# A change to a kernel

A Trainium2 kernel in raw Bass. Each change is traced through the code before it is run; then its result is given, and at the end why.

## The inputs

From the reference program:

~~~python
D_MODEL = 1024
BATCH = 1
SEQ = 512
DEPTH = 2
HEAD_DIM = 64
H_A = D_MODEL // HEAD_DIM
KV_A = 4
G_A = H_A // KV_A
WINDOW_A = 128
BLOCK_A = 128
H_B = D_MODEL // HEAD_DIM
DILATED_GROUPS = ((128, 1), (512, 4), (2048, 16))
N_GROUPS_B = len(DILATED_GROUPS)
BLOCK_B = 64
D_FF = -(-8 * D_MODEL // (3 * 256)) * 256
RMS_EPS = 1e-6
NEG = -1e30
DEPTH_2 = 1
CTX_LEN = 256
GRID_W = 64
H_M = 8
D_HM = 64
W_M = H_M * D_HM
H_R = 8
D_HR = 64
W_R = H_R * D_HR
MIX_W = W_M + W_R
W_LORA = 64
A_LORA = 64
G_LORA = 128
CONV_K = 3
CONV_CH = 2 * W_M + 3 * W_R
SECTION_WIDTHS = (W_M, W_M, W_R, W_R, W_R, W_M, W_M, 4 * H_M, W_LORA, W_LORA, A_LORA, G_LORA)
IN_COLS = sum(SECTION_WIDTHS)
SPLIT_POINTS = tuple(int(v) for v in np.cumsum(SECTION_WIDTHS)[:-1])
CHUNK = 64
N_GROUPS = 4
E_PER_GROUP = 8
N_EXPERTS = N_GROUPS * E_PER_GROUP
TOP_K_IN_GROUP = 2
D_EXPERT = 512
MOE_BLOCK = 256
ALPHA = (2.0 * DEPTH_2) ** 0.25
BETA = (8.0 * DEPTH_2) ** -0.25
DECAY_SCALE = math.exp(-0.5)
def setup_inputs(seed=0):
    out = dict(first_inputs(seed))
    for name, value in second_inputs(seed + 1).items():
        if name != "x":
            out[name + "_2"] = value
    return out
def setup_inputs(seed=0):
    import zlib
    import numpy as np
    out = dict(_drawn_inputs(seed))
    spreads = {}
    factors = {'norm_mix': 3.337,
     'sink_a': 21.344,
     'ctx_2': 3.955,
     'c_ctx_2': 3.542,
     'm_bias_i_2': 14.157,
     'm_bias_f_2': 2.698,
     'm_norm_w_2': 4.641,
     'r_kk_2': 138.409,
     'r_ka_2': 3.158,
     'r_norm_w_2': 4.119,
     'r_norm_b_2': 19.394,
     'ln2_b_2': 2.823,
     'rt_g_b_2': 19.681,
     'rt_e_b_2': 14.563}
    for name, (base, spread) in spreads.items():
        noise = np.random.default_rng([zlib.crc32(name.encode()), seed]).standard_normal(out[name].shape)
        drawn = base * np.exp(spread * noise) if base else spread * noise
        out[name] = jnp.asarray(drawn.astype(out[name].dtype))
    for name, factor in factors.items():
        out[name] = (out[name] * factor).astype(out[name].dtype)
    return out
~~~

## The kernel

This version passes the check below. Parts that the changes do not touch are left out, as marked.

~~~python
from contextlib import ExitStack
import numpy as np
import concourse.bass as bass
from concourse import mybir
F32 = mybir.dt.float32
F32R = mybir.dt.float32r
U32 = mybir.dt.uint32
ALU = mybir.AluOpType
ACT = mybir.ActivationFunctionType
AX = mybir.AxisListType
P = 128
D = 1024
DC = D // P
T = 512
TT = T // P
DH = 64
# ... lines 17 to 53 left out
    def end(self, units, ahead=0):
# ... lines 55 to 62 left out
    def feed(self, sp, units, ahead=RING, first=0):
# ... lines 64 to 69 left out
        whole = last // RING
# ... lines 71 to 79 left out
    whole = count // step if count // step >= least else 0
# ... lines 81 to 93 left out
    def semaphores(self, name, names):
        fresh = [self.nc.alloc_semaphore(f"{name}_{n}") for n in names]
        if self.retired:
            self.nc.clear_and_free_semaphores(self.retired)
        self.retired = fresh
        return fresh
# ... lines 100 to 179 left out
        def sb(n, shape, dt=F32):
            return ctx.enter_context(nc.sbuf_tensor(f"{name}_{n}", shape, dt))
        hidden = sb("hidden_hi", [P, FC, T], F32R), sb("hidden_lo", [P, FC, T], F32R)
        silu, whole = sb("silu", [P, 2, T]), sb("whole", [P, 2, T])
# ... lines 184 to 188 left out
        sq = Squares(c, x, squares_of, (squares, added_up))
        gate_done, silu_ready, whole_ready, hidden_hi_ready, hidden_ready, down_done, added = normed.use(rest)
        bank = c.bank
# ... lines 192 to 298 left out
        self.c, self.src, self.parts, self.rows, self.scale, self.shift, self.kept = c, src, parts, rows, scale, shift, kept
# ... lines 300 to 317 left out
    def center(self, dve):
        dve.wait_ge(self.summed, 1)
        dve.tensor_scalar(self.rows[:, 0, :], self.c.bank[7][:, 0:CTX], 1.0 / D, None, ALU.mult).then_inc(self.mean_ready, 1)
        dve.wait_ge(self.mean_ready, 1)
        for k in range(DC):
            dve.tensor_tensor(self.src[:, k, :], self.src[:, k, :], self.rows[:, 0, :], ALU.subtract).then_inc(self.centered, 1)
# ... lines 324 to 358 left out
        sq = Squares(c, x, ctx.enter_context(nc.sbuf_tensor(f"{name}_squares", [P, 2, T], F32)), (squared, added_up))
        bank = c.bank
# ... lines 361 to 440 left out
    bank = c.bank
# ... lines 442 to 445 left out
        chunk_done, copied, v_done, v_copied, scale_loaded, constants_loaded = normed.use(fresh)
# ... lines 447 to 533 left out
        def sb(n, shape):
            return ctx.enter_context(nc.sbuf_tensor(f"ada_{n}", shape, F32))
        self.c, self.w, self.cond, self.bias, self.mod, self.mod1 = c, w, cond, bias, mod, mod1
        self.n_out = 6 * DC
        self.groups = U_ADA // 2
        self.spread, self.pick, self.rows = sb("spread", [P, DC, ADA_WIDE]), sb("pick", [P, ADA_WIDE]), sb("rows", [P, self.n_out * P])
# ... lines 540 to 559 left out
        rows = self.rows[:, :].rearrange("p (m q i) -> p q m i", q=ADA_TILES, i=ADA_WIDE)
# ... lines 561 to 579 left out
def attention_stage(nc, c, w, items, name, sink, project=None, modulation=None):
    N = len(items)
# ... lines 582 to 586 left out
    with ExitStack() as ctx:
        def sb(n, shape):
            return ctx.enter_context(nc.sbuf_tensor(f"{name}_{n}", shape, F32))
# ... lines 590 to 602 left out
        pairs = project.pairs if project else 0
# ... lines 604 to 617 left out
        with nc.Block() as block:
# ... lines 619 to 746 left out
            def _(act):
# ... lines 748 to 751 left out
                for i in range(N + LAG):
                    if i < N:
                        it = items[i]
                        act.wait_ge(negtop_ready, i + 1)
                        for half in HALVES:
                            act.activation(prob[:, i % SB, half, 0:it.keys], prob[:, i % SB, half, 0:it.keys], ACT.Exp,
                                           bias=negtop[:, i, half:half + 1], accum_out=den[:, i, half:half + 1]).then_inc(prob_ready, 1)
# ... lines 759 to 781 left out
        rows = [slice(half * DH, (half + 1) * DH) for half in range(2)]
# ... lines 783 to 791 left out
def attention_b_items(qk, v, dist, o):
    items = []
    for m in range(DC):
        heads = [2 * m, 2 * m + 1]
        rows = [slice(half * DH, (half + 1) * DH) for half in range(2)]
        cols = [slice(h * DH, (h + 1) * DH) for h in heads]
# ... lines 798 to 808 left out
class ProjectB:
    chunks, pairs, units = 6, DC, U_QK_B * DC
    def __init__(self, c, h, qk, scale):
        self.c, self.h, self.qk, self.scale = c, h, qk, scale
    def copy(self, eng, w, pair, j, done, copied):
        n = pair * self.chunks + j
        if n % 2 == 0:
            eng.wait_ge(done, n // 2 + 1)
        else:
            eng.wait_ge(w.used, w.at + n // 2 + 1)
        src, dst, rstd = self.c.bank[7][:, :], self.qk[pair % 2][:, j, :], self.c.rstd[:, :]
        if j != 1:
            src, rstd = (v.rearrange("p (i r) -> p r i", r=4) for v in (src, rstd))
            dst = dst.rearrange("p (r i) -> p r i", r=4)
        if j % 2 == 0:
            eng.scalar_tensor_tensor(out=dst, in0=src, scalar=self.scale[:, pair:pair + 1], in1=rstd, op0=ALU.mult, op1=ALU.mult).then_inc(copied, 1)
        else:
            eng.tensor_tensor(dst, src, rstd, ALU.mult).then_inc(copied, 1)
def values_b_stage(nc, c, w, h, x, gain, v, dist, constants):
    with ExitStack() as ctx:
# ... lines 829 to 834 left out
        with nc.Block() as block:
# ... lines 836 to 870 left out
            def _(act):
# ... lines 872 to 875 left out
                for n in range(6):
# ... lines 877 to 882 left out
                    for t in range(2):
                        act.activation(v[:, n // 2, t, n % 2 * T:(n % 2 + 1) * T], c.bank[n % 2 * 4 + t][:, :], ACT.Copy,
                                       scale=columns(n, t)).then_inc(copied_act, 1)
# ... lines 886 to 897 left out
DM = 512
MC = DM // P
NH = 8
CTX = 256
TA = CTX + T
TAT = TA // P
# ... lines 904 to 906 left out
DECAY = float(np.exp(-0.5))
# ... lines 908 to 924 left out
        self.c, self.x, self.kept, self.h, self.scale, self.shift, self.pads, self.loads = c, x, kept, h, scale, shift, pads, loads
        self.z, self.sq = room[:, 0:DC, :], room[:, DC:DC + 2, :]
# ... lines 927 to 933 left out
        for to, of in self.loads:
# ... lines 935 to 999 left out
    def step(ins, wait=True):
# ... lines 1001 to 1007 left out
class Gates:
# ... lines 1009 to 1012 left out
        self.low, self.b, self.m, g.inter, self.reset = (buffer(n, i) for i, n in enumerate(("low", "bm", "m", "inter", "reset")))
        self.small = nc.alloc_sbuf_tensor_at("gates_small", [GR, 2, TAT], F32, offset=at + 4 * TA * 5)
        g.bm, g.rows = self.b, (self.low, self.reset, self.m)
    def use(self, semaphores):
        (self.dve_step, self.neg_ready, self.exp_ready, self.ln_ready, self.pre_ready, self.post_ready, self.turned, self.cleared) = semaphores
    def vector(self, dve):
        R = slice(0, GR)
        u, g, small = self.u, self.g, self.small
        low, m, b, reset = (x[R, :] for x in (self.low, self.m, self.b, self.reset))
        def tiles(x):
            return x.rearrange("p (j t) -> p j t", t=P)
# ... lines 1024 to 1047 left out
        for d in range(2):
            side = slice(SIDE[d], SIDE[d] + 8)
            end = 0 if d else P - 1
# ... lines 1051 to 1062 left out
        act.activation(b, b, ACT.Ln, bias=1.0).then_inc(self.ln_ready, 1)
# ... lines 1064 to 1074 left out
def project_in_stage(nc, c, w, h, u, pads, entry, gates, constants):
# ... lines 1076 to 1097 left out
    with nc.Block() as block:
# ... lines 1099 to 1114 left out
        def _(pe):
            entry.tensor(pe)
            for n, (kind, m) in enumerate(items):
# ... lines 1118 to 1123 left out
                wide = P // 2 if kind in ("la", "li", "lf") else P
# ... lines 1125 to 1188 left out
        def _(dve):
            entry.vector(dve)
            for m in range(CONV_CHUNKS):
# ... lines 1192 to 1196 left out
                def weight(dy, dx):
                    col = COLS["conv"] + (3 * dy + dx) * CONV_CHUNKS + m
# ... lines 1199 to 1224 left out
def gates_stage(nc, c, u, g, constants):
    cols_copied, spread, spread_copied, constants_loaded = c.semaphores("gates", ("cols_copied", "spread", "spread_copied", "constants_loaded"))
    with nc.Block() as block:
# ... lines 1228 to 1233 left out
        def _(pe):
            for d in range(2):
                for mm in range(MC):
# ... lines 1237 to 1240 left out
                    end = 0 if d else P - 1
# ... lines 1242 to 1254 left out
def mlstm_stage(nc, c, u, g, hsum):
    with ExitStack() as ctx:
        def sb(n, shape):
            return ctx.enter_context(nc.sbuf_tensor(f"ml_{n}", shape, F32))
# ... lines 1259 to 1273 left out
        with nc.Block() as block:
# ... lines 1275 to 1344 left out
            def _(dve):
# ... lines 1346 to 1360 left out
                def weigh(n):
                    for q in range(2):
                        i = first_of[n] + q
                        dve.wait_ge(exp_ready, i + 1)
# ... lines 1365 to 1371 left out
                for n, (d, p, t) in enumerate(steps):
                    following = shown[shown.index(n) + 1] if n in shown[:-1] else None
                    if p < TAT - 1:
# ... lines 1375 to 1378 left out
                        dve.tensor_tensor(kw[:, n % 2, :].rearrange("p (h e) -> p h e", e=DH),
                                          ktm[:, t, :].rearrange("p (h e) -> p h e", e=DH),
                                          wts.unsqueeze(2).broadcast_to([P, NH, DH]), ALU.mult).then_inc(kw_ready, 1)
# ... lines 1382 to 1388 left out
                    if t >= 2:
                        for q in range(2):
# ... lines 1391 to 1394 left out
                            dve.tensor_tensor(small[:, 0, i % 2, :], o[:, :, DH], g.cols[:, 2 * TAT + t, rows], ALU.max).then_inc(den_step, 1)
# ... lines 1396 to 1408 left out
                    if p < TAT - 1:
                        dve.wait_ge(gain_done, n + 1)
                        dve.tensor_tensor(state[:, d, :, :], state[:, d, :, :],
                                          g.decay[:, d, :, t:t + 1].broadcast_to([P, MC, DH + 1]), ALU.mult).then_inc(state_step, 1)
                        dve.wait_ge(state_step, 2 * n + 3)
                        dve.tensor_tensor(state[:, d, :, :], state[:, d, :, :],
# ... lines 1415 to 1428 stand in the diff
        small_at = c.ring_at + 4 * (RB * TAT * 4 * P + 3 * DM)
        edges = nc.alloc_sbuf_tensor_at("rp_edges", [P, 2, 2, MC, TAT], F32, offset=small_at)
        one_ka = nc.alloc_sbuf_tensor_at("rp_one_ka", [P, MC], F32, offset=small_at + 4 * 4 * MC * TAT)
        early = nc.alloc_sbuf_tensor_at("rp_early", [P, RB * TAT * 4 * P], F32, offset=c.ring_at)
        sq = early[:, 0:2 * TA].rearrange("p (i t) -> p i t", t=TA)
        rk = early[:, 2 * TA:2 * TA + 2 * T].rearrange("p (i t) -> p i t", t=T)
        grown = early[:, 2 * TA + 2 * T:2 * TA + 2 * T + MC * TA].rearrange("p (m t) -> p m t", t=TA)
# ... lines 1436 to 1458 stand in the diff
                for s in stored:
# ... lines 1460 to 1474 stand in the diff
                    else:
                        pe.wait_ge(padded, 1)
                    ms = slice(m * P, (m + 1) * P)
                    pe.matmul(c.wide[2][:, 0:T], lowrank[:, 1, ms], u.la[:, CTX:TA], start=True, stop=True)
                    pe.matmul(c.wide[2][:, T:TA], lowrank[:, 1, ms], u.la[:, 0:CTX], start=True, stop=True).then_inc(a_done, 1)
                def squares(m):
                    pe.wait_ge(sq_ready, m + 1)
                    rows = slice(32 * m, 32 * m + 32)
                    pe.matmul(c.wide[3][rows, 0:T], c.same[:, 48:80], sq[:, m % 2, CTX:TA], start=True, stop=True)
                    pe.matmul(c.wide[3][rows, T:TA], c.same[:, 48:80], sq[:, m % 2, 0:CTX], start=True, stop=True).then_inc(square_summed, 1)
                def spread_root(m):
                    pe.wait_ge(rn_ready, 1)
                    pe.wait_ge(heads_ready, 1)
                    if m >= 1:
                        pe.wait_ge(kh_ready, m)
                    pe.matmul(c.wide[3][:, 0:T], heads[:, m, :], rn[:, 0:T], start=True, stop=True)
                    pe.matmul(c.wide[3][:, T:TA], heads[:, m, :], rn[:, T:TA], start=True, stop=True).then_inc(spread, 1)
                def bonus(m):
                    pe.wait_ge(rk_ready, m + 1)
                    if m < 2:
                        pe.wait_ge(a_ready, MC)
                    else:
                        pe.wait_ge(bonus_ready, m - 1)
                    pe.matmul(c.bank[4 + m % 2][:, :], c.same[:, :], rk[:, m % 2, :], start=True, stop=True).then_inc(bonus_done, 1)
                def gate(m):
                    if m < 2:
                        pe.wait_ge(bonus_ready, m + 3)
                    else:
                        pe.wait_ge(g_ready, m - 1)
                    pe.matmul(c.bank[4 + m % 2][:, :], lowrank[:, 2, m * P:(m + 1) * P], u.lg[:, :], start=True, stop=True).then_inc(g_done, 1)
                def turn(t):
                    if t < 2:
                        pe.wait_ge(kh_ready, MC)
                    else:
                        pe.wait_ge(v_copied, t - 1)
# ... lines 1510 to 1582 stand in the diff
                        gate(2 * i - 2)
                        gate(2 * i - 1)
                    if i in (3, 4, 5):
                        values(2 * i - 6)
                        values(2 * i - 5)
                act.wait_ge(edge_ready, 2)
# ... lines 1589 to 1617 stand in the diff
                    dve.wait_ge(grown_ready, m + 1)
                    dve.tensor_tensor(r.kmod[:, m, :], grown[:, m, :], kk[:, m, :], ALU.mult).then_inc(kmod_ready, 1)
                    dve.wait_ge(kmod_ready, m + 1)
                    if m >= 2:
                        dve.wait_ge(bonus_done, m - 1)
                    dve.scalar_tensor_tensor(out=rk[:, m % 2, :], in0=rr[:, m, CTX:TA], scalar=col("r_bonus", m), in1=r.kmod[:, m, CTX:TA],
                                             op0=ALU.mult, op1=ALU.mult).then_inc(rk_ready, 1)
                def minus(m):
                    dve.wait_ge(kh_ready, m + 1)
                    dve.wait_ge(grown_ready, m + 1)
                    dve.scalar_tensor_tensor(out=r.a[:, m, :], in0=r.a[:, m, :], scalar=-1.0, in1=r.kh[:, m, :], op0=ALU.mult,
                                             op1=ALU.mult).then_inc(minus_ready, 1)
                def bonus(m):
                    dve.wait_ge(bonus_done, m + 1)
                    dve.tensor_tensor(r.bonus[:, m, :], c.bank[4 + m % 2][:, :], rv[:, m, CTX:TA], ALU.mult).then_inc(bonus_ready, 1)
                step = chain_of(dve, gain_step)
                def gain(d):
                    step(dve.tensor_tensor(f.gain[:, d, :, :], edges[:, d, 1, :, :], edges[:, d, 0, :, :], ALU.subtract))
                    pairs = list(zip(ORDER[d], ORDER[d][1:]))
                    for now, then in pairs:
                        add = dve.tensor_tensor(f.gain[:, d, :, now:now + 1], f.gain[:, d, :, now:now + 1], edges[:, d, 0, :, then:then + 1], ALU.add)
                        if (now, then) == pairs[-1]:
# ... lines 1640 to 1658 stand in the diff
                dve.reciprocal(rn[:, :], rn[:, :]).then_inc(rn_ready, 1)
                keys(0)
                norm(0)
# ... lines 1662 to 1672 left out
                bonus(2)
                minus(3)
                bonus(3)
# ... lines 1676 to 1696 stand in the diff
    with ExitStack() as ctx:
        def sb(n, shape, dt=F32):
            return ctx.enter_context(nc.sbuf_tensor(f"rw_{n}", shape, dt))
        both = range(2)
        G = [nc.alloc_sbuf_tensor_at("rw_G0", [P, 2, NH, 4 * P], F32, offset=room.ring_at), sb("G1", [P, 2, NH, 4 * P])]
        F = [nc.alloc_sbuf_tensor_at("rw_F0", [P, 2, MC, 4, P], F32, offset=room.x_at), sb("F1", [P, 2, MC, 4, P])]
# ... lines 1703 to 1705 left out
        tm = [sb(f"tm{d}", [P, 2, DM]) for d in both]
        base, U = [sb(f"base{d}", [P, NH, DH]) for d in both], [sb(f"U{d}", [P, NH, DH]) for d in both]
        baseT = [base[d][:, :, :].rearrange("p h e -> p (h e)").rearrange("p (m t) -> p m t", t=P) for d in both]
        S, S2 = [sb(f"S{d}", [P, MC, DH]) for d in both], [sb(f"S2{d}", [P, MC, DH]) for d in both]
        sq, st = base[0][:, :, :].rearrange("p h e -> p (h e)"), sb("st", [P, TT, 4, NH])
# ... lines 1711 to 1713 left out
        fresh = c.semaphores("rw", [f"{n}{d}" for n in names for d in both] + ["norm_step", "var_ready", "root_ready", "normed", "turned", "mixed", "masks_loaded",
# ... lines 1715 to 1719 left out
        norm_step, var_ready, root_ready, normed, turned, mixed_ready, masks_loaded, x_taken, rows_stored = fresh[2 * len(names):]
# ... lines 1721 to 1738 left out
        with nc.Block() as block:
            @block.sync
            def _(sp):
                for p in range(TAT):
# ... lines 1743 to 1746 left out
                    if p == 0:
                        for to, of in masks.loads:
                            sp.dma_start(to, of).then_inc(masks_loaded, 16)
                    if p == 2:
                        for to, of in stores:
                            sp.dma_start(to, of, allow_slow_non_contiguous=True).then_inc(rows_stored, 16)
                sp.wait_ge(rows_stored, 16 * len(stores))
            @block.gpsimd
            def _(pool):
                def fill(p, d):
# ... lines 1757 to 1759 left out
                    for y in (X, XT):
                        pool.tensor_copy(y[d][:, p % 2, :, :], masks.ident[:, :].unsqueeze(1).broadcast_to([P, NH, DH])).then_inc(filled[d], 1)
# ... lines 1762 to 1784 left out
            def _(pe):
# ... lines 1786 to 1797 left out
                def pairs(p, d, m):
# ... lines 1799 to 2128 left out
class HeadNorm:
    NAMES = ("hn_heads_ready", "hn_summed", "hn_centered", "hn_squared", "hn_square_summed", "hn_var_ready", "hn_root_ready", "hn_rstd_ready",
             "hn_gain_ready", "hn_spread", "hn_shift_ready", "hn_scaled", "hn_gained", "hn_mixed_ready", "x_back")
    def __init__(self, ctx, nc, c, mixed, g, bonus):
        self.c, self.g, self.bonus = c, g, bonus
        self.y = [mixed[:, MC + m, :] for m in range(MC)]
        self.sq, self.gain = (ctx.enter_context(nc.sbuf_tensor(f"hn_{n}", [P, MC, T], F32)) for n in ("sq", "gain"))
# ... lines 2136 to 2142 left out
    def col(self, name, m):
        return self.c.cols[:, COLS[name] + m:COLS[name] + m + 1]
# ... lines 2145 to 2218 left out
def route_stage(nc, c, w, o, x, kept, g, bonus, rows, hT, consts, loads, route, tokens):
    NR = E_GROUPS + EXPERTS
    rt, rt_bias, iota, earlier, pairs = consts
    with ExitStack() as ctx:
        def sb(n, shape, dt=F32):
            return ctx.enter_context(nc.sbuf_tensor(f"rt_{n}", shape, dt))
# ... lines 2225 to 2227 left out
        eg, sums, group = sb("eg", [P, TT, E_GROUPS]), sb("sums", [P, TT, 8]), sb("group", [P, TT])
        oh, pick, own = sb("oh", [P, TT, E_GROUPS]), sb("pick", [P, TT, E_GROUPS, E_EACH]), sb("own", [P, TT, E_EACH])
# ... lines 2230 to 2244 left out
        before, total = counts[:, 0:TT * EXPERTS], counts[:, TT * EXPERTS:]
        logits, SLOTS_AT = c.bank[2][:, 0:TT * NR], c.bank[1][:, 0:2 * P]
        TURN = c.wide[0], c.wide[2]
        with nc.Block() as block:
# ... lines 2249 to 2350 left out
            def _(dve):
# ... lines 2352 to 2354 left out
                for t in range(TT):
# ... lines 2356 to 2359 left out
                    for half in range(2):
                        cols = slice(half * T, (half + 1) * T)
# ... lines 2362 to 2420 left out
                def spread(v):
# ... lines 2422 to 2472 left out
        def sb(n, shape, dt=F32):
            return ctx.enter_context(nc.sbuf_tensor(f"ex_{n}", shape, dt))
        w_hi, w_lo = [sb(f"w_hi{i}", [P, UNIT], F32R) for i in range(RING)], [sb(f"w_lo{i}", [P, UNIT], F32R) for i in range(RING)]
        rows, results = route.tokens, sb("results", [P, 2, D])
# ... lines 2477 to 2681 left out
def tail_stage(nc, c, route, pair_rows, rows, rows_loaded, out):
    with ExitStack() as ctx:
        def sb(n, shape):
            return ctx.enter_context(nc.sbuf_tensor(f"tail_{n}", shape, F32))
        both, x = sb("both", [P, TT, 2, D]), route.normed
# ... lines 2687 to 2689 left out
        loaded, (grown, scaled, summed, gated, added, placed, stored) = fresh[:TT], fresh[TT:]
# ... lines 2691 to 2723 left out
def load_stage(nc, pairs, name):
    done = nc.alloc_semaphore(name)
# ... lines 2726 to 2733 left out
def second_block(nc, c, w, a, x, mod, mod1, ctx_parts, out, upto, dump):
    with ExitStack() as block_ctx:
        def sb(n, shape, dt=F32):
            return block_ctx.enter_context(nc.sbuf_tensor(n, shape, dt))
# ... lines 2738 to 2744 left out
        tokens, pair_rows = [nc.dram_tensor(n, shape, F32, kind="Internal").ap() for n, shape in (("tokens", [T, D]), ("pair_rows_out", [2 * T, D]))]
# ... lines 2746 to 2749 left out
        with ExitStack() as mixer_ctx:
            def sm(n, shape, dt=F32):
                return mixer_ctx.enter_context(nc.sbuf_tensor(n, shape, dt))
# ... lines 2753 to 2765 left out
            with ExitStack() as in_ctx:
                def si(n, shape, dt=F32):
                    return in_ctx.enter_context(nc.sbuf_tensor(n, shape, dt))
# ... lines 2769 to 2771 left out
                with ExitStack() as m_ctx:
                    def smm(n, shape, dt=F32):
                        return m_ctx.enter_context(nc.sbuf_tensor(n, shape, dt))
# ... lines 2775 to 2779 left out
                    with ExitStack() as p_ctx:
                        def sp_(n, shape, dt=F32):
                            return p_ctx.enter_context(nc.sbuf_tensor(n, shape, dt))
# ... lines 2783 to 2797 left out
                        r.lowrank = nc.alloc_sbuf_tensor_at("lowrank", [P, 3, DM], F32, offset=c.ring_at + 4 * 2 * TAT * 4 * P)
                        constants = [(u.pair[:, :, :], a["pair_rows"]), (u.never[:, :, :], a["never"])]
                        project_in_stage(nc, c, w, h_parts, u, pads, entry, gates, constants)
                    if upto == 6:
                        return dump(u.conv)
                    g.cols = smm("gate_cols", [P, 3 * TAT, GR])
                    g.sc = nc.alloc_sbuf_tensor_at("ml_sc", [P, 4, 4, P], F32, offset=c.ring_at)
                    g.hout = raw[:, 2 * DM:3 * DM].rearrange("p (i e t) -> p i e t", i=2, t=DH)
                    g.qi, g.decay = view(4096, 2 * MC, T).rearrange("p (d m) t -> p d m t", d=2), smm("decay", [P, 2, MC, TAT])
                    g.ktm = view(8192, TAT, DM)
                    g.kw, g.expo = view(2048, 2, DM), view(3072, 8, P).rearrange("p (i e) t -> p i e t", i=2)
                    gates_stage(nc, c, u, g, [(r.lowrank[:, :, :], a["lowrank"])])
                    mlstm_stage(nc, c, u, g, hsum)
# ... lines 2811 to 2817 stand in the diff
                masks.level = r_ctx.enter_context(nc.sbuf_tensor("level_mask", [P, 2, LEVELS - 1, DH], U32))
                masks.ident = r_ctx.enter_context(nc.sbuf_tensor("half_ident", [P, DH], F32))
                masks.loads = [(masks.ident[:, :], a["half_ident"]), (masks.level[:, :, :, :], a["level_mask"]), (masks.pair[:, :, :], a["pair_mask"])]
# ... lines 2821 to 2823 left out
            if upto == 8:
                return dump(mixed)
            rt, rt_bias = sm("rt", [P, DC, E_GROUPS + EXPERTS]), sm("rt_bias", [P, E_GROUPS + EXPERTS])
            iota, earlier, pairs = sm("iota", [P, P]), sm("earlier", [P, P]), sm("pairs", [P, 2, TT, 2])
# ... lines 2828 to 2834 left out
        rows, rows_loaded = Bag(), nc.alloc_semaphore("tail_rows_loaded")
        rows.gate, rows.scale, rows.shift = [sb(f"tail_row_{n}", [P, D])[:, :] for n in ("g2", "ln2_g", "ln2_b")]
# ... lines 2837 to 2842 left out
COLS = {}
def columns(names):
    at = 0
    for n, wide in names:
        COLS[n] = at
# ... lines 2848 to 2852 left out
def first_block(nc, c, w, a, x, mod, mod1, ctx_parts, upto, dump):
    with ExitStack() as first:
        h = tuple(first.enter_context(nc.sbuf_tensor(n, [P, DC, T], F32R)) for n in ("h_hi", "h_lo"))
        w.hi = [first.enter_context(nc.sbuf_tensor(f"unit_hi{i}", [P, UNIT], F32R)) for i in range(2)]
        c.rstd, c.squares = (first.enter_context(nc.sbuf_tensor(n, [P, T], F32)) for n in ("rstd", "squares"))
        c.rstd_columns = first.enter_context(nc.sbuf_tensor("rstd_columns", [P, 2, TT], F32))
        with ExitStack() as layer:
            def sl(n, shape):
                return layer.enter_context(nc.sbuf_tensor(n, shape, F32))
            q, k_, v, o = sl("q_a", [P, DC, T]), sl("k_a", [P, 2, T]), sl("v_a", [P, TT, 2 * P]), sl("o_a", [P, DC, T])
            dist, sink, scale = sl("dist_a", [P, 3 * P]), sl("sink", [P, HEADS]), sl("q_scale_a", [P, DC])
# ... lines 2864 to 2879 left out
        with ExitStack() as layer:
            def sl(n, shape, dt=F32):
                return layer.enter_context(nc.sbuf_tensor(n, shape, dt))
# ... lines 2883 to 2885 left out
            dist, scale = sl("dist_b", [P, TT, T + 2 * P], mybir.dt.bfloat16), sl("q_scale_b", [P, DC])
# ... lines 2887 to 2896 left out
def program(nc, a, out, upto=99, dump=None):
    with ExitStack() as ctx:
        def sb(n, shape, dt=F32):
            return ctx.enter_context(nc.sbuf_tensor(n, shape, dt))
# ... lines 2901 to 2907 left out
        c.wide = [ctx.enter_context(nc.psum_tensor(f"wide{i}", [P, 1024], F32)) for i in range(4)]
        c.bank = [c.wide[i // 2][:, i % 2 * 512:(i % 2 + 1) * 512] for i in range(8)]
        c.ident = sb("ident", [P, P])
        c.ones = sb("ones", [P, P])
        c.cols = sb("cols", [P, N_COLS])
        c.x_at = -(-nc.sbuf_base // 32) * 32
# ... lines 2914 to 2946 left out
def first_block_units(i):
    order = [m // 4 * 8 + m % 4 + 4 * half for m in range(DC) for half in range(2)]
# ... lines 2949 to 2961 left out
    for m in range(DC):
        cols = slice(m * P, (m + 1) * P)
# ... lines 2964 to 2967 left out
def second_block_units(i):
# ... lines 2969 to 2971 left out
    zeros = np.zeros((D, P), w_in.dtype)
# ... lines 2973 to 2983 left out
def distances():
# ... lines 2985 to 2988 left out
    own = np.abs(i - np.arange(P)[None, :])
# ... lines 2990 to 2995 left out
def query_scales():
    heads_a = [[m // 4 * 8 + m % 4 + 4 * half for half in range(2)] for m in range(DC)]
    heads_b = [[2 * m + half for half in range(2)] for m in range(DC)]
    return [np.repeat(np.array([[DH ** -0.5 / -slopes()[h] for h in hs] for hs in heads], np.float32).T, DH, 0) for heads in (heads_a, heads_b)]
def mixer_constants():
    pair = np.zeros((P, 8, P), np.float32)
    for d in range(2):
        for h in range(NH):
            pair[SIDE[d] + h, d * MC + h // 2, h % 2 * DH:h % 2 * DH + DH] = 1
    i = np.arange(P)
    same = (i[:, None] // DH == i[None, :] // DH).astype(np.float32)
    before = [i[:, None] < i[None, :], i[:, None] > i[None, :]]
    upto = [b | np.eye(P, dtype=bool) for b in before]
    never = np.stack([np.where(u_, 0, -1e30) for u_ in upto], 1).astype(np.float32)
# ... lines 3010 to 3015 stand in the diff
        high, low = i[:, None] >> k & 1, i[None, :] >> k & 1
        level[:, 0, k, :] = in_block & (high == 1) & (low == 0)
        level[:, 1, k, :] = in_block & (high == 0) & (low == 1)
    return {"pair_rows": pair, "same": same, "never": never, "pair_mask": pair_mask,
# ... lines 3020 to 3026 stand in the diff
    i = {k: np.asarray(v) for k, v in i.items()}
    dist_a, dist_b = distances()
    q_scale_a, q_scale_b = query_scales()
    of = lambda name: i[name + "_2"][0].reshape(-1)
    cols = [i["norm_mix"][0], i["norm_mix"][1], i["norm_ffn"][0], i["norm_ffn"][1], i["norm_final"], of("conv_w"), of("r_w0"),
            of("r_a0"), of("r_kk"), of("r_ka"), of("r_bonus"), of("m_norm_w"), of("r_norm_w"), of("r_norm_b")]
    gate_bias = np.zeros((64, 2), np.float32)
    for n, name in enumerate(("m_bias_i_2", "m_bias_f_2")):
        gate_bias[0:NH, n], gate_bias[32:32 + NH, n] = i[name][0]
    lowrank = np.zeros((P, 3, DM), np.float32)
# ... lines 3037 to 3042 stand in the diff
        "ctx": feature_major(i["ctx_2"][0]),
        "cond": np.ascontiguousarray(np.stack([feature_columns(i["c_2"][0]), feature_columns(i["c_ctx_2"])], 2)),
        "ada_b": np.ascontiguousarray(feature_columns(i["b_ada_2"][0])),
        "cols": np.ascontiguousarray(np.concatenate([feature_columns(v) for v in cols], 1)),
        "gate_bias": gate_bias,
        "lowrank": lowrank,
        "rt": np.ascontiguousarray(rt.reshape(DC, P, -1).transpose(1, 0, 2)),
        "rt_bias": np.concatenate([i["rt_g_b_2"][0], i["rt_e_b_2"][0]]),
        "ln_rows": np.stack([i[name + "_2"][0] for name in ("ln1_g", "ln1_b", "ln2_g", "ln2_b")]),
        "ident": np.eye(P, dtype=np.float32),
        "dist_a": dist_a,
        "dist_b": dist_b,
# ... lines 3055 to 3061 stand in the diff
    from concourse.bass_utils import run_bass_kernel_spmd
    nc = bacc.Bacc("TRN2", target_bir_lowering=False, num_devices=1)
    arrays = {"in_" + k: v for k, v in arrays_of(inputs).items()}
# ... lines 3065 to 3068 left out
    return np.ascontiguousarray(result.transpose(1, 0, 2).reshape(T, D))[None]
~~~

## The check

Each version is built for the chip and then run in the instruction-level simulator with its race detector on. The run must end, and the outputs must be finite and agree with the reference within bounds. A version can fail by a data race, a semaphore race, a deadlock, NaN or inf, wrong values, a read of memory that it has not written, or a refusal by the build. The simulator fills memory that was never written with NaN and refuses most reads of bytes that still belong to an earlier tile. The race detector takes semaphore waits and drains, with what follows from them, as order. Queue order serves between TensorE's matmuls and transposes, except in the row-tile case below; on another engine it does not order a compute instruction's write after an earlier compute instruction's read, whatever the distance. It also counts as data races, when nothing orders them, two engines on one PSUM bank and 32-partition quadrant, reads included; two matmuls from different row tiles of one tiling mode into one bank and quadrant; and two Pool instructions in which different Q7 cores both read or both write the same 16 partitions, the cores being counted from each operand's start partition. A wait on an engine's compute instruction covers its earlier compute instructions. Most reads of SBUF or PSUM bytes last written under another tensor's name are refused, padding included.

## Change 1, to the kernel above

~~~diff
--- before.py
+++ after.py
@@ -1415,14 +1415,13 @@
                                           GAIN[n % 2][:, 0:MC * (DH + 1)].rearrange("p (m e) -> p m e", e=DH + 1),
                                           ALU.add).then_inc(state_step, 1)
 LEVELS = 7
-def rwkv_prepare_stage(nc, c, u, r, f):
+def rwkv_prepare_stage(nc, c, u, r, f, rates_of):
     N = 2 * MC
     RB = 2
     with ExitStack() as ctx:
         def sb(n, shape):
             return ctx.enter_context(nc.sbuf_tensor(f"rp_{n}", shape, F32))
-        sg, cum = sb("sg", [P, N, TA]), sb("cum", [P, RB, TA])
-        rn, resets = sb("rn", [P, TA]), [nc.alloc_sbuf_tensor_at("rp_reset0", [P, TA], F32, offset=c.x_at + 4 * RB * (2 * TA + 8)), sb("reset1", [P, TA])]
+        sg, rn, rates = sb("sg", [P, TAT, 2, DM]), sb("rn", [P, TA]), sb("rates", [P, DM + 2 * (P + 2)])
         up = nc.alloc_sbuf_tensor_at("rp_up", [P, RB, TA], F32, offset=c.x_at)
         down = nc.alloc_sbuf_tensor_at("rp_down", [P, RB, TAT, P + 1], F32, offset=c.x_at + 4 * RB * TA)
         out = nc.alloc_sbuf_tensor_at("rp_out", [P, RB, TAT, 4, P], F32, offset=c.ring_at)
@@ -1436,23 +1435,28 @@
         heads = early[:, 2 * TA + 2 * T + MC * TA:2 * TA + 2 * T + MC * TA + MC * P].rearrange("p (m q) -> p m q", q=P)
         lowrank = r.lowrank
         (z_done, sg_ready, kap_ready, sq_ready, square_summed, a_done, a_ready, grown_ready, safe_ready, root_ready, rn_ready, heads_ready,
-         spread, kh_ready, kmod_ready, rk_ready, minus_ready, bonus_done, bonus_ready, g_done, g_ready, turned, v_copied, reset_ready, scanned,
-         edges_ready, s_ready, exp_ready, m_done, stored0, stored1, one_ka_ready, gain_step, edge_ready, gain_ready, padded) = c.semaphores("rp", (
+         spread, kh_ready, kmod_ready, rk_ready, minus_ready, bonus_done, bonus_ready, g_done, g_ready, turned, v_copied, rates_loaded, summed,
+         edges_ready, exp_ready, m_done, stored0, stored1, one_ka_ready, gain_step, edge_ready, gain_ready, padded) = c.semaphores("rp", (
              "z_done", "sg_ready", "kap_ready", "sq_ready", "square_summed", "a_done", "a_ready", "grown_ready", "safe_ready", "root_ready",
              "rn_ready", "heads_ready", "spread", "kh_ready", "kmod_ready", "rk_ready", "minus_ready", "bonus_done", "bonus_ready", "g_done",
-             "g_ready", "turned", "v_copied", "reset_ready", "scanned", "edges_ready", "s_ready", "exp_ready", "m_done",
+             "g_ready", "turned", "v_copied", "rates_loaded", "summed", "edges_ready", "exp_ready", "m_done",
              "stored0", "stored1", "one_ka_ready", "gain_step", "edge_ready", "gain_ready", "padded"))
         stored = stored0, stored1
         col = lambda name, m: c.cols[:, COLS[name] + m:COLS[name] + m + 1]
         rr, kk, rv = (u.conv[:, n * MC:(n + 1) * MC, :] for n in (2, 3, 4))
         order = [(m, d) for m in range(MC) for d in range(2)]
-        mid, end = (63, 64), (P - 1, 0)
+        offset, since = rates[:, 0:DM], rates[:, DM:].rearrange("p (d t) -> p d t", d=2)
         own, other = (slice(1, P + 1), slice(0, P)), (slice(0, P), slice(1, P + 1))
         def tiles(x):
             return x.rearrange("p (j t) -> p j t", t=P)
+        def halves(x):
+            return x.rearrange("p (h j) t -> p h j t", h=2)
+        def sums(i):
+            return c.wide[i % 2][:, :].rearrange("p (h x) -> p h x", h=2)[:, :, 0:3 * (P + 2)].rearrange("p h (j t) -> p h j t", t=P + 2)
         with nc.Block() as block:
             @block.sync
             def _(sp):
+                sp.dma_start(rates[:, :], rates_of).then_inc(rates_loaded, 16)
                 for i, (m, d) in enumerate(order):
                     sp.wait_ge(m_done, i + 1)
                     sp.dma_start(f.scratch[d, :, :, m].rearrange("t p a x -> p t a x"), out[:, i % RB, :, :, :]).then_inc(stored[i % RB], 16)
@@ -1460,15 +1464,25 @@
                     sp.wait_ge(s, 16 * N // RB)
             @block.tensor
             def _(pe):
-                def z(m):
-                    if m >= 1:
-                        pe.wait_ge(sg_ready, 2 * m)
-                    for to, of in ((slice(0, T), slice(CTX, TA)), (slice(T, TA), slice(0, CTX))):
-                        for d in range(2):
-                            rows = slice(64 * d, 64 * d + 64)
-                            mm = pe.matmul(c.wide[d][:, to], lowrank[rows, 0, m * P:(m + 1) * P], u.lw[rows, of], start=True, stop=True)
-                            if to.start == T:
-                                mm.then_inc(z_done, 1)
+                def z(n):
+                    j, d = n // 2, n % 2
+                    if n == 0:
+                        pe.wait_ge(rates_loaded, 16)
+                    if n >= 4:
+                        pe.wait_ge(sg_ready, n - 3)
+                    rows = slice(64 * d, 64 * d + 64)
+                    pe.matmul(c.bank[n % 4][:, :], c.ones[rows, :], offset[rows, :], start=True, stop=False)
+                    pe.matmul(c.bank[n % 4][:, :], u.lw[rows, j * P:(j + 1) * P], lowrank[rows, 0, :], start=False, stop=True).then_inc(z_done, 1)
+                def summed_up(i):
+                    m, d = order[i]
+                    if i < 2:
+                        pe.wait_ge(sg_ready, 2 * TAT)
+                    else:
+                        pe.wait_ge(exp_ready, i - 1)
+                        pe.wait_ge(edges_ready, i - 1)
+                    for j in range(TAT):
+                        mm = pe.matmul(sums(i)[:, j // 3, j % 3, :], sg[:, j, d, m * P:(m + 1) * P], since[:, d, :], start=True, stop=True)
+                    mm.then_inc(summed, 1)
                 def a(m):
                     if m >= 1:
                         pe.wait_ge(a_ready, m)
@@ -1510,73 +1524,71 @@
                     for m in range(MC):
                         mm = pe.matmul(c.bank[6 + t % 2][:, m * P:(m + 1) * P], rv[:, m, t * P:(t + 1) * P], c.ident[:, :], start=True, stop=True)
                     mm.then_inc(turned, 1)
-                z(0)
-                a(0)
                 for m in range(MC):
                     squares(m)
+                a(0)
+                for n in range(4):
+                    z(n)
                 for m in range(1, MC):
                     a(m)
-                z(1)
                 spread_root(0)
                 spread_root(1)
                 bonus(0)
-                z(2)
                 spread_root(2)
                 bonus(1)
                 spread_root(3)
-                z(3)
+                for n in range(4, 2 * TAT):
+                    z(n)
                 bonus(2)
                 bonus(3)
+                summed_up(0)
+                summed_up(1)
                 for m in range(MC):
                     gate(m)
                 for t in range(TAT):
+                    summed_up(t + 2)
                     turn(t)
             @block.scalar
             def _(act):
-                def sigmoid(i):
-                    m, d = order[i]
-                    b = c.cols[:, COLS["r_w0"] + d * MC + m:COLS["r_w0"] + d * MC + m + 1]
-                    act.wait_ge(z_done, i + 1)
-                    act.activation(sg[:, i, CTX:TA], c.wide[i % 2][:, 0:T], ACT.Sigmoid, bias=b)
-                    act.activation(sg[:, i, 0:CTX], c.wide[i % 2][:, T:TA], ACT.Sigmoid, bias=b).then_inc(sg_ready, 1)
+                def sigmoid(n):
+                    act.wait_ge(z_done, n + 1)
+                    act.activation(sg[:, n // 2, n % 2, :], c.bank[n % 4][:, :], ACT.Sigmoid).then_inc(sg_ready, 1)
                 def rate(m):
                     act.wait_ge(a_done, m + 1)
                     act.activation(r.a[:, m, CTX:TA], c.wide[2][:, 0:T], ACT.Sigmoid, bias=col("r_a0", m))
                     act.activation(r.a[:, m, 0:CTX], c.wide[2][:, T:TA], ACT.Sigmoid, bias=col("r_a0", m)).then_inc(a_ready, 1)
                 def exponents(i):
                     m, d = order[i]
-                    act.wait_ge(s_ready, i + 1)
+                    act.wait_ge(summed, i + 1)
                     if i >= RB:
                         act.wait_ge(m_done, i - RB + 1)
-                    act.activation(down[:, i % RB, :, own[d]], tiles(cum[:, i % RB, :]), ACT.Exp, scale=-DECAY)
-                    act.activation(down[:, i % RB, :, P * d:P * d + 1], edges[:, d, 0, m, :].unsqueeze(2), ACT.Exp, scale=DECAY)
-                    act.activation(up[:, i % RB, :], cum[:, i % RB, :], ACT.Exp, scale=DECAY).then_inc(exp_ready, 1)
+                    act.activation(halves(down[:, i % RB, :, own[d]]), sums(i)[:, :, :, 0:P], ACT.Exp, scale=-DECAY)
+                    act.activation(halves(down[:, i % RB, :, P * d:P * d + 1]), sums(i)[:, :, :, P:P + 1], ACT.Exp, scale=DECAY)
+                    act.activation(halves(tiles(up[:, i % RB, :])), sums(i)[:, :, :, 0:P], ACT.Exp, scale=DECAY).then_inc(exp_ready, 1)
                 def gate(m):
                     act.wait_ge(g_done, m + 1)
                     act.copy(r.g[:, m, :], c.bank[4 + m % 2][:, :]).then_inc(g_ready, 1)
                 def values(t):
                     act.wait_ge(turned, t + 1)
                     act.copy(r.vtm[:, t, :], c.bank[6 + t % 2][:, :]).then_inc(v_copied, 1)
-                sigmoid(0)
-                sigmoid(1)
                 for m in range(MC):
-                    act.activation(r.kh[:, m, :], kk[:, m, :], ACT.Copy, scale=col("r_kk", m)).then_inc(kap_ready, 1)
-                    act.wait_ge(kap_ready, m + 1)
                     if m >= 2:
                         act.wait_ge(square_summed, m - 1)
-                    act.activation(sq[:, m % 2, :], r.kh[:, m, :], ACT.Square).then_inc(sq_ready, 1)
-                rate(0)
-                rate(1)
+                    act.activation(sq[:, m % 2, :], kk[:, m, :], ACT.Square, scale=col("r_kk", m)).then_inc(sq_ready, 1)
+                for m in range(2):
+                    act.activation(r.kh[:, m, :], kk[:, m, :], ACT.Copy, scale=col("r_kk", m)).then_inc(kap_ready, 1)
                 act.wait_ge(safe_ready, 1)
                 act.activation(rn[:, :], rn[:, :], ACT.Sqrt).then_inc(root_ready, 1)
-                rate(2)
-                rate(3)
+                for m in range(2, MC):
+                    act.activation(r.kh[:, m, :], kk[:, m, :], ACT.Copy, scale=col("r_kk", m)).then_inc(kap_ready, 1)
                 act.wait_ge(one_ka_ready, 1)
-                act.wait_ge(a_ready, MC)
                 for m in range(MC):
+                    rate(m)
+                for m in range(MC):
+                    act.wait_ge(a_ready, m + 1)
                     act.activation(grown[:, m, :], r.a[:, m, :], ACT.Identity, bias=one_ka[:, m:m + 1], scale=col("r_ka", m)).then_inc(grown_ready, 1)
-                for i in range(2, N):
-                    sigmoid(i)
+                for n in range(2 * TAT):
+                    sigmoid(n)
                 for i in range(N):
                     exponents(i)
                     if i in (1, 2):
@@ -1589,29 +1601,14 @@
                 act.activation(f.gain[:, :, :, :], f.gain[:, :, :, :], ACT.Exp, scale=-DECAY).then_inc(gain_ready, 1)
             @block.vector
             def _(dve):
-                def scan(i):
-                    m, d = order[i]
-                    s_, q, reset = sg[:, i, :], cum[:, i % RB, :], resets[d]
-                    dve.wait_ge(sg_ready, i + 1)
-                    if i >= RB:
-                        dve.wait_ge(exp_ready, i - RB + 1)
-                    if d == 0:
-                        dve.tensor_tensor_scan(q, reset[:, :], s_, 0.0, ALU.mult, ALU.add).then_inc(scanned, 1)
-                    else:
-                        dve.tensor_tensor_scan(q[:, ::-1], reset[:, ::-1], s_[:, ::-1], 0.0, ALU.mult, ALU.add).then_inc(scanned, 1)
                 def edge(i):
                     m, d = order[i]
-                    q = cum[:, i % RB, :]
-                    dve.wait_ge(scanned, i + 1)
-                    dve.tensor_copy(edges[:, d, 0, m, :], q[:, mid[d]:TA:P]).then_inc(edges_ready, 1)
-                    dve.tensor_copy(edges[:, d, 1, m, :], q[:, end[d]:TA:P]).then_inc(edges_ready, 1)
-                def center(i):
-                    m, d = order[i]
-                    q = cum[:, i % RB, :]
-                    dve.wait_ge(edges_ready, 2 * i + 2)
-                    dve.tensor_tensor(tiles(q), tiles(q), edges[:, d, 0, m, :].unsqueeze(2).broadcast_to([P, TAT, P]), ALU.subtract).then_inc(s_ready, 1)
+                    dve.wait_ge(summed, i + 1)
+                    dve.tensor_copy(edges[:, d, :, m, :].rearrange("p e (h j) -> p e h j", h=2),
+                                    sums(i)[:, :, :, P:P + 2].rearrange("p h j e -> p e h j")).then_inc(edges_ready, 1)
                 def norm(m):
                     dve.wait_ge(spread, m + 1)
+                    dve.wait_ge(kap_ready, m + 1)
                     dve.tensor_tensor(r.kh[:, m, CTX:TA], r.kh[:, m, CTX:TA], c.wide[3][:, 0:T], ALU.mult)
                     dve.tensor_tensor(r.kh[:, m, 0:CTX], r.kh[:, m, 0:CTX], c.wide[3][:, T:TA], ALU.mult).then_inc(kh_ready, 1)
                 def keys(m):
@@ -1640,19 +1637,9 @@
                             add.then_inc(edge_ready, 1)
                         else:
                             step(add)
-                dve.memset(resets[0][:, :], 1.0).then_inc(reset_ready, 1)
-                dve.memset(resets[1][:, :], 1.0).then_inc(reset_ready, 1)
                 dve.memset(u.la[64:P, :], 0.0).then_inc(padded, 1)
                 dve.tensor_scalar(one_ka[:, :], c.cols[:, COLS["r_ka"]:COLS["r_ka"] + MC], -1.0, 1.0, ALU.mult, ALU.add).then_inc(one_ka_ready, 1)
-                dve.wait_ge(reset_ready, 2)
-                dve.memset(resets[0][:, 0:TA:P], 0.0).then_inc(reset_ready, 1)
-                dve.memset(resets[1][:, P - 1:TA:P], 0.0).then_inc(reset_ready, 1)
                 dve.tensor_copy(heads.rearrange("p m (a q) -> p (m a) q", a=2), c.ident[:, 0:P:16].unsqueeze(2).broadcast_to([P, 2 * MC, DH])).then_inc(heads_ready, 1)
-                dve.wait_ge(reset_ready, 4)
-                for i in range(RB):
-                    scan(i)
-                    edge(i)
-                    center(i)
                 dve.wait_ge(square_summed, MC)
                 dve.tensor_scalar(rn[:, :], c.wide[3][:, 0:TA], 1e-24, None, ALU.max).then_inc(safe_ready, 1)
                 dve.wait_ge(root_ready, 1)
@@ -1676,21 +1663,17 @@
                 dve.wait_ge(minus_ready, MC)
                 for i, (m, d) in enumerate(order):
                     x = out[:, i % RB, :, :, :]
-                    dve.wait_ge(exp_ready, i + 1)
-                    if i + RB < N:
-                        scan(i + RB)
-                    elif i == N - RB:
+                    edge(i)
+                    if i == N - 1:
+                        dve.wait_ge(edges_ready, N)
                         gain(0)
                         gain(1)
+                    dve.wait_ge(exp_ready, i + 1)
                     if i >= RB:
                         dve.wait_ge(stored[i % RB], 16 * (i // RB))
                     dve.tensor_tensor(x[:, :, 1, :], tiles(rr[:, m, :]), down[:, i % RB, :, own[d]], ALU.mult)
-                    if i + RB < N:
-                        edge(i + RB)
                     dve.tensor_tensor(x[:, :, 0, :], tiles(r.kh[:, m, :]), down[:, i % RB, :, other[d]], ALU.mult)
                     dve.tensor_tensor(x[:, :, 2, :], tiles(r.a[:, m, :]), tiles(up[:, i % RB, :]), ALU.mult)
-                    if i + RB < N:
-                        center(i + RB)
                     dve.tensor_tensor(x[:, :, 3, :], tiles(r.kmod[:, m, :]), tiles(up[:, i % RB, :]), ALU.mult).then_inc(m_done, 1)
 SLOTS = 4
 def rwkv_stage(nc, c, r, f, masks, hsum, mixed, mo, room, stores):
@@ -2811,7 +2794,7 @@
                     if upto == 7:
                         return dump(hsum)
                 r.a, r.kh, r.kmod = u.conv[:, 0:MC, :], u.conv[:, MC:2 * MC, :], u.conv[:, 3 * MC:4 * MC, :]
-                rwkv_prepare_stage(nc, c, u, r, f)
+                rwkv_prepare_stage(nc, c, u, r, f, a["rates"])
             with ExitStack() as r_ctx:
                 masks = Bag()
                 masks.pair = r_ctx.enter_context(nc.sbuf_tensor("pair_mask", [P, 2, 4 * P], F32))
@@ -3010,6 +2993,8 @@
     pair_mask = np.stack([np.concatenate([np.roll(b, DH, 0), u_, b, u_], 1) for b, u_ in zip(before, upto)], 1).astype(np.float32)
     token = P * np.arange(TT)[None, :, None] + i[:, None, None] + np.zeros((1, 1, 2), int)
     pairs = np.stack([token, 2 * token + np.arange(2)], 3).transpose(0, 2, 1, 3).astype(np.float32) + 1
+    whole = np.ones((P, 1), bool)
+    since = [np.concatenate([u_.astype(np.float32) - u_[:, mid:mid + 1], u_[:, mid:mid + 1], whole], 1) for u_, mid in zip(upto, (DH - 1, DH))]
     level = np.zeros((P, 2, LEVELS - 1, P), np.uint32)
     for k in range(LEVELS - 1):
         in_block = i[:, None] >> (k + 1) == i[None, :] >> (k + 1)
@@ -3020,7 +3005,7 @@
             "level_mask": np.concatenate([level[:DH, :, :, :DH], level[DH:, :, :, DH:]]),
             "half_ident": np.tile(np.eye(DH, dtype=np.float32), (2, 1)),
             "iota": np.tile(np.arange(P, dtype=np.float32), (P, 1)),
-            "earlier": before[0].astype(np.float32), "pairs": pairs}
+            "earlier": before[0].astype(np.float32), "pairs": pairs, "since": np.concatenate(since, 1)}
 def feature_major(v):
     return np.ascontiguousarray(v.T.reshape(-1, P, v.shape[0]).transpose(1, 0, 2))
 def arrays_of(i):
@@ -3037,6 +3022,9 @@
     lowrank[:, 0, :] = i["r_wB_2"][0].reshape(P, DM)
     lowrank[:64, 1, :], lowrank[:, 2, :] = i["r_aB_2"][0], i["r_gB_2"][0]
     rt = np.concatenate([i["rt_g_2"][0], i["rt_e_2"][0]], 1)
+    constants = mixer_constants()
+    offset = np.zeros((P, DM), np.float32)
+    offset[0::DH] = i["r_w0_2"][0].reshape(2, DM)
     return {
         "weights": np.concatenate([*first_block_units(i), *second_block_units(i)]),
         "x": feature_major(i["x"][0]),
@@ -3055,7 +3043,8 @@
         "q_scale_a": np.ascontiguousarray(q_scale_a),
         "q_scale_b": np.ascontiguousarray(q_scale_b),
         "sink": np.ascontiguousarray(i["sink_a"][0]),
-        **mixer_constants(),
+        "rates": np.concatenate([offset, constants.pop("since")], 1).astype(np.float32),
+        **constants,
     }
 def kernel(**inputs):
     import concourse.bacc as bacc
~~~

### Trace

1. Hunks in order.
- Allocation: `cum` and `resets` go. `sg` becomes [P, 6, 2, 512], and `rates` [P, 772] is new.
- Semaphores: `reset_ready`, `scanned` and `s_ready` go; `rates_loaded` and `summed` come. New views `offset`, `since`, `halves` and `sums(i)` on `c.wide[i % 2]`; one DMA into `rates`.
- TensorE: `z(n)` for n = 0..11 writes `c.bank[n % 4]`; `summed_up(i)` writes `sums(i)`.
- TensorE order changes. On ScalarE `sigmoid(n)` reads `bank[n % 4]`, `exponents` now reads `sums(i)`, and the Square and Copy of `kk` are reordered.
- VectorE: `scan` and `center` go, `edge(i)` reads `sums(i)`, `norm` gains a `kap_ready` wait.
- The reset memsets and the first scans go.
- Final VectorE loop: `edge(i)` moves to the top of trip i, `gain` moves to i = 7.
- Host side: the call passes `a["rates"]`; `since` and `offset` are built.

2. Space and names. `sg` was 8·768·4 = 24576 B and is 6·2·512·4 = 24576 B. `cum` (6144 B) and `reset1` (3072 B) leave, `rates` adds 772·4 = 3088 B, so the total falls. The tuple and the name list both drop three names and gain two in the same positions. The host `rates` has 512 + 2·130 = 772 columns, as allocated.

3. Is `rates` written before it is read? `z(0)` opens with `pe.wait_ge(rates_loaded, 16)`, and every later reader of `offset` and `since` is a TensorE matmul behind it. The single DMA has its own semaphore.

4. `z(n)` and row tiles. d = n % 2 and bank = n % 4, so rows 0:64 write banks 0 and 2 only, and rows 64:128 write banks 1 and 3 only. No bank takes two row tiles. Each group is `start=True` then `start=False` over the same 512 columns, K = 64, M = 128. Reuse: `z(4)` waits `sg_ready >= 1`, which is `sigmoid(0)` on bank 0; `z(11)` waits 8, which is `sigmoid(7)` on bank 3. `summed_up(0)` and `summed_up(1)` wait `sg_ready >= 12`, covering all twelve reads and all of `sg`.

5. Geometry of `sums(i)`. `wide[i % 2]` splits as h = 2 halves of 512, one bank each. Three outputs of 130 columns sit at 0, 130 and 260, ending at 390 ≤ 512. Each matmul has `start=True, stop=True` and nothing accumulates, so cleared written-bits do no harm. Even i uses banks 0 and 1, odd i banks 2 and 3, all 128 partitions. Columns 390:512 are never read through `sums`.

6. Values. `upto[0][s, t]` is s ≤ t, so `sg.T @ since` gives the running sum minus its value at column 63, which is what `center` produced with mid = 63; d = 1 uses s ≥ t with mid = 64. Column 128 is the sum at mid (old `edges[:, d, 0]`), column 129 the whole tile (old `edges[:, d, 1]`). `offset` holds `r_w0` in rows 0 and 64, which `c.ones[rows, :]` spreads over all tokens. Tile j of `u.lw` is tile j of the old `sg` axis. The arithmetic matches the old version.

7. `kk` and `r.kh`. `r.kmod` aliases `kk`, and `keys(m)` overwrites it after `dve.wait_ge(grown_ready, m + 1)`. The `grown` activations follow all Square and Copy reads of `kk` on ScalarE, and a wait covers earlier instructions. `norm(m)` reads `r.kh` behind the new `dve.wait_ge(kap_ready, m + 1)`. `sq` slots still turn on `square_summed >= m - 1`, and `grown[m]` reads `r.a[m]` after `a_ready >= m + 1`.

8. Can the new order deadlock? Lines 1662 to 1672 of the VectorE order are left out. On the printed lines:
- ScalarE runs Squares, `Sqrt` (needs `safe_ready`, from `square_summed` 4), four `rate`, four `grown`, then the sigmoids. `a(m)` waits `a_ready` m for m ≥ 1, `a(0)` waits `padded` 1 from VectorE, and `z(0..3)` have no ScalarE wait of their own.
- `gate(2)` and `gate(3)` on TensorE need `g_ready` 1 and 2, given at ScalarE trip i = 1, which needs `summed` 2, issued before.
- `summed_up(2)` needs `exp_ready` 1 and `edges_ready` 1.
- `turn(2)` needs `v_copied` 1, from trip 3, which needs `summed` 4, issued ahead of `turn(1)`.
- `turn(4)` and `turn(5)` need `v_copied` 3 and 4 from trip 4 (`summed` 5, `turned` 3 and 4).
- `summed_up(7)` needs `exp_ready` 6, raised before `values(4)` blocks, and `edges_ready` 6, from `edge(5)`, which needs only `summed` 6 and trip 4's waits.
- `act.wait_ge(edge_ready, 2)` comes after `exponents(7)`, and `gain` needs only `edges_ready` 8.

No cycle appears in these.

9. Overwrite of `sums(i)`. `summed_up(i)` for i ≥ 2 waits `exp_ready >= i - 1` and `edges_ready >= i - 1`, that is `exponents(i - 2)` and `edge(i - 2)`, the two readers of that `wide`. `edge` now increments once per trip, so i = 7 waits 6, which is `edge(5)`. The write is ordered after both reads.

10. Are the two readers of `sums(i)` ordered against each other? ScalarE: `act.wait_ge(summed, i + 1)`, then three activations on `sums(i)`. VectorE: `dve.wait_ge(summed, i + 1)`, then `tensor_copy` from `sums(i)[:, :, :, P:P + 2]`. The loop reads `edge(i)` first and `dve.wait_ge(exp_ready, i + 1)` only afterwards.
- i = 0: VectorE has waited on `minus_ready` 4, on `bonus_done`, and on `summed` 1. These reach ScalarE only up to `sigmoid(11)`. ScalarE has waited on `summed` 1, which carries nothing of `edge(0)`. Both engines read banks 0 and 1 in all four quadrants, released by the same increment.
- i = 1: VectorE knows `exp_ready` 1 only, so `edge(1)` and `exponents(1)` meet on banks 2 and 3.
- i = 4: ScalarE waits `m_done >= 3`, from trip 2, and `summed` 5 implies `edge(2)`; VectorE knows `exp_ready` 4, which is `exponents(3)`. Neither side names the other's access of trip 4.
- i = 7: the same, with `m_done` 6 and `exp_ready` 7.

The Trainium skill, page "PSUM — Partial Sum Buffer", states that a ScalarE read and a VectorE read on one bank and quadrant collide, also at disjoint columns, and that the reads can return wrong data. The check counts this pair as a data race. In the old code both engines read `cum` in SBUF, ordered by `s_ready`, and that wait left with `center`. Nothing replaces it on any of the eight trips.

11. Remaining places. `down` gets 128 columns through `own[d]` and column `P * d`, all 129. `gain` reads `edges` after `dve.wait_ge(edges_ready, N)`, which orders it behind the eighth copy. Writes to `up` and `down` still wait `m_done >= i - 1`. The new operands are fp32, ScalarE and VectorE may read PSUM, and `edge` has one PSUM input.

12. Weighing. Space, shapes, values and the wait graph hold on the printed lines. The one fault found is the unordered pair `edge(i)` and `exponents(i)` on the banks of `c.wide[i % 2]`. It is a missing order, present on every schedule, first met at i = 0 on banks 0 and 1. The forecast is a PSUM bank conflict reported as a data race.

Verdict before the run: it fails with a data race (chance of passing: 4 in 100).

### Result

The version failed with a data race.

~~~text
PsumBankConflict: PSUM bank conflict (core 0): Activation READ(wide0) and the earlier DVE READ(wide0) both use PSUM bank 0, partitions 0-31, and nothing orders them: the earlier instruction is DVE instruction #1632 and engine Activation is only synchronized with DVE instructions through #1625.
Prior Instruction I-14362 : DVE TensorCopy wait:S[rp_summed]>=1 out=[dt.float32@rp_edges_13957_set:[[96, 128], [24, 2], [1, 6]]] in=[dt.float32@wide0_set+128:[[1024, 128], [1, 2], [512, 2], [130, 3]]]  update:S[rp_edges_ready]++1
Current Instruction I-14238 : ACT Activation wait:S[rp_summed]>=1 out=[dt.float32@rp_down_13955_set+1:[[1548, 128], [129, 6], [1, 128]]] in=[dt.float32@wide0_set:[[1024, 128], [512, 2], [130, 3], [1, 128]], 0, -0.6065306597126334, 0] func=ActivationFunctionType.Exp 
~~~

## Trying a fix

Step 10 found this: DVE #1632 is `edge(0)` and the Activation instruction is the first `Exp` of `exponents(0)`, both released by `rp_summed` >= 1, on bank 0, partitions 0-31, while Activation knows DVE only through #1625. An `edges_ready` wait before the ScalarE reads must order all eight pairs.

~~~diff
--- before.py
+++ after.py
@@ -1561,4 +1561,5 @@
                     m, d = order[i]
                     act.wait_ge(summed, i + 1)
+                    act.wait_ge(edges_ready, i + 1)
                     if i >= RB:
                         act.wait_ge(m_done, i - RB + 1)
~~~

`exponents(i)` now starts after the copy of `edge(i)`, and `edge(i + 2)` already follows `exp_ready` of trip i, so the two readers of one `wide` are ordered both ways. The new risk is a deadlock, but `edge(i)` needs only `summed` i + 1 and earlier trips, and `summed_up(i)` needs only trips up to i - 2. No space or count changes. What remains is a fault in left-out lines or one hidden behind this stop. Chance of passing: 86 in 100.

The patched version passed the check.

The pass confirms that `edges_ready` orders both readers on all eight trips without deadlock; the patched version was not run on a chip. It cures the fault but gives up an overlap: `edge(i)` follows the products of trip i - 1, so `exponents(i)` does too. The forecast's "needs only trips up to i - 2" is false for `summed_up(2)`: it follows `gate(3)`, which needs trip 1. Likewise `edge(0)` also follows `minus_ready`.

## Why change 1 failed

The Trainium skill, page "PSUM — Partial Sum Buffer", gives the rule: two engines on one bank and quadrant collide, reads against reads included, at disjoint columns too. Before the change both engines read `cum` in SBUF, where these two reads need no order, and `s_ready` ordered them in any case.

A chip would be harmed where the two reads overlap: that page reports `PSUM_COLLISION` and wrong read data (not run here).

The trace in hindsight. Steps 9 and 10 decided it and hold: step 9 orders the next overwrite behind both readers, and step 10 asks for the order between the readers themselves. Step 8 examined the wait graph on the printed lines, and the left-out VectorE lines 1662 to 1672 stayed open there. The patched version keeps the `z`, `since`, `offset` and `edge` code, so its pass settles in the simulator the doubts on values, space, operand legality and those left-out lines. The message shows only trip 0; that trips 1 to 7 had the same fault rests on the code.

To carry over. When a change moves a buffer with readers on both ScalarE and VectorE from SBUF into PSUM, check that waits, direct or through another engine, order the two reads wherever they share a bank and a quadrant. A shared wait on the producing matmul does not, even for disjoint columns.
